# Adaptive-norm transformer block: Fourier, attention and gating branches, convolutional FFN

A Trainium2 kernel in Tile, and a series of changes to it. Each change is traced through the code, then its result is given.

The kernel streams packed weights from DRAM into three `raw` buffers and splits most chunks into high and low F32R parts, those that go through `split_w` in the three-slot tags `whi` and `wlo`. `proj_a` and `proj_b` accumulate matmuls over these parts into PSUM tiles of tag `acc`, and evacuation functions copy, activate or multiply the sums into SBUF. Calls of `weights` also step background generators: `bg["jobs"]` builds modulation rows and columns, and `bg["jobs2"]` runs the attention heads. The branch outputs overwrite `rb_hi` and `rb_lo`, are gated and projected into `x2`, and a gated feed-forward network then adds to `x2`. The framework derives every semaphore from the recorded reads and writes, and a tile takes its slot at its first write, after every access to the earlier holder.

## The inputs

The reference program's inputs, by name, type and shape:

~~~text
x: float32 [1, 256, 2048]
c: float32 [1, 2048]
ctx: float32 [1, 256, 2048]
c_ctx: float32 [2048]
ada_w: float32 [1, 2048, 12288]
ada_b: float32 [1, 12288]
norm1_w: float32 [1, 2048]
norm2_w: float32 [1, 2048]
w_in: float32 [1, 2048, 10752]
na_rpb: float32 [1, 8, 15, 31]
gmlp_norm_w: float32 [1, 512]
gmlp_ws: float32 [1, 4, 128, 128]
gmlp_bs: float32 [1, 4, 128]
w_f_out: float32 [1, 512, 2048]
w_na_out: float32 [1, 1024, 2048]
w_c_out: float32 [1, 512, 2048]
w_o: float32 [1, 2048, 2048]
ffn_up: float32 [1, 2048, 11264]
ffn_conv_w: float32 [1, 3, 5632]
ffn_conv_b: float32 [1, 5632]
ffn_down: float32 [1, 5632, 2048]
final_norm_w: float32 [2048]
~~~

## The kernel

This version passes the check below.

~~~python
from contextlib import ExitStack
import concourse.bass as bass
import concourse.tile as tile
from concourse import mybir
from concourse._compat import with_exitstack
from concourse.masks import make_identity
F32 = mybir.dt.float32
F32R = mybir.dt.float32r
AF = mybir.ActivationFunctionType
ALU = mybir.AluOpType
AX = mybir.AxisListType
PSUM = bass.MemoryType.PSUM
P = 128
D = 2048
KT = D // P
T = 256
NT = T // P
NH = 8
FF = 5632
FT = FF // P
CH = [12, 12, 10, 10]
RAWN = 3072
NRAW = 336
NB = D // 512
EPS = 1e-6
KH = 6
RAW_BUFS = 3
WK_BUFS = 3
T2K = 6
T1K = 3
A2K = 4
ACC = 4
MISC = 2
ATT_STEP = 2
HID_BUFS = 15
AHEAD = 3
SCALE = float(P) ** -0.5
@with_exitstack
def block_kernel(ctx: ExitStack, tc: tile.TileContext, a: dict):
    nc = tc.nc
    act, dve, pe = nc.scalar, nc.vector, nc.tensor
    const = ctx.enter_context(tc.tile_pool(name="const", bufs=1))
    rawp = ctx.enter_context(tc.tile_pool(name="rawp", bufs=RAW_BUFS))
    spl = ctx.enter_context(tc.tile_pool(name="spl", bufs=3))
    tmp = ctx.enter_context(tc.tile_pool(name="tmp", bufs=T2K))
    small = ctx.enter_context(tc.tile_pool(name="small", bufs=4))
    pp = {}
    def psum_phase(name, **bufs):
        if pp:
            pp["stack"].close()
        pp["stack"] = ExitStack()
        pp["pool"] = pp["stack"].enter_context(tc.tile_pool(name="ps_" + name, bufs=1, space=PSUM))
        pp["bufs"] = bufs
    def psum(tag="acc"):
        return pp["pool"].tile([P, 512], F32, name="ps_" + tag, tag=tag, bufs=pp["bufs"][tag])
    def t2k():
        return tmp.tile([P, 512], F32, name="t2k", tag="t2k")
    def t1k(tag="t1k", bufs=T1K):
        return tmp.tile([P, T], F32, name=tag, tag=tag, bufs=bufs)
    stream = a["stream"]
    cur = {"raw": None, "n": 0, "off": RAWN}
    def chunk(n, *key):
        if cur["off"] + n > RAWN:
            cur["raw"] = rawp.tile([P, RAWN], F32, name="raw", tag="raw")
            nc.sync.dma_start(cur["raw"], a["w"][cur["n"]])
            cur["n"] += 1
            cur["off"] = 0
        o = cur["off"]
        cur["off"] += n
        stream.append((cur["n"] - 1, o, n) + key)
        return cur["raw"][:, o:o + n]
    def split(src, hi, lo):
        act.copy(hi, src)
        dve.tensor_tensor(lo, src, hi.bitcast(F32), op=ALU.subtract)
    def split_w(src, n):
        hi = spl.tile([P, 1024], F32R, name="whi", tag="whi")
        lo = spl.tile([P, 1024], F32R, name="wlo", tag="wlo")
        split(src, hi[:, :n], lo[:, :n])
        return hi, lo
    def mm3(out, l_hi, l_lo, r_hi, r_lo, start, stop):
        pe.matmul(out, l_hi, r_hi, start=start, stop=False)
        pe.matmul(out, l_hi, r_lo, start=False, stop=False)
        pe.matmul(out, l_lo, r_hi, start=False, stop=stop)
    ident = const.tile([P, P], F32, name="ident")
    make_identity(nc, ident)
    ones = const.tile([P, P], F32, name="ones")
    nc.gpsimd.memset(ones, 1.0)
    eps = const.tile([P, 1], F32, name="eps")
    nc.gpsimd.memset(eps, EPS)
    def load_const(name, shape):
        t = const.tile(shape, F32, name=name + "_sb")
        nc.gpsimd.dma_start(t, a[name])
        return t
    cc = load_const("cc", [P, KT, 2])
    sel = load_const("sel", [4, 2])
    adab = load_const("adab", [P, 4, KT, 2])
    nw = load_const("nw", [P, 2, KT, 2])
    convs = load_const("convs", [P, FT, 4])
    bst = load_const("bst", [P, 4])
    sc = const.tile([P, KT, 2], F32, name="sc")
    act.activation(sc, cc, AF.Silu)
    cst = const.tile([P, KT, 4], F32R, name="cst")
    act.copy(cst[:, :, 0:2], sc)
    dve.tensor_tensor(cst[:, :, 2:4], sc, cst[:, :, 0:2].bitcast(F32), op=ALU.subtract)
    rb_pool = ctx.enter_context(tc.tile_pool(name="rb", bufs=1, side="left"))
    rb_hi = rb_pool.tile([P, KT, T], F32R, name="rb_hi")
    rb_lo = rb_pool.tile([P, KT, T], F32R, name="rb_lo")
    ra_stack = ExitStack()
    ra_pool = ra_stack.enter_context(tc.tile_pool(name="ra", bufs=1, side="right"))
    ra_hi = ra_pool.tile([P, KT, T], F32R, name="ra_hi")
    ra_lo = ra_pool.tile([P, KT, T], F32R, name="ra_lo")
    x_stack = ExitStack()
    xp = x_stack.enter_context(tc.tile_pool(name="xp", bufs=1))
    xs = xp.tile([P, KT, 512], F32, name="xs")
    for i in range(4):
        nc.sync.dma_start(xs[:, 4 * i:4 * i + 4, :], a["xct"][:, 4 * i:4 * i + 4, :])
    psum_phase("in", acc=KH, misc=8 - KH)
    ssq = psum("misc")
    for k in range(KT):
        sq = t2k()
        act.activation(sq, xs[:, k, :], AF.Square)
        pe.matmul(ssq, ones, sq, start=(k == 0), stop=(k == KT - 1))
    rstd_x = xp.tile([P, 512], F32, name="rstd_x")
    act.activation(rstd_x, ssq, AF.Sqrt, bias=eps, scale=1.0 / D)
    dve.reciprocal(rstd_x, rstd_x)
    wkp = x_stack.enter_context(tc.tile_pool(name="wkp", bufs=WK_BUFS))
    kps = [psum() for _ in range(KH)]
    halves = ((ra_hi, ra_lo), (rb_hi, rb_lo))
    for g in range(8):
        pm = psum("misc")
        for c in range(8):
            hi, lo = split_w(chunk(1024, "ada_e", g, c), 1024)
            for j in range(2):
                kk = c * 2 + j
                pe.matmul(pm[0:4], cst[:, kk, :], hi[:, j * 512:(j + 1) * 512], start=(kk == 0), stop=False)
                pe.matmul(pm[0:4], cst[:, kk, :], lo[:, j * 512:(j + 1) * 512], start=False, stop=(kk == KT - 1))
        rows = t2k()
        act.copy(rows[0:4], pm[0:4])
        pc = psum("misc")
        for j in range(4):
            pe.matmul(pc[:, 2 * j:2 * j + 2], rows[0:4, j * P:(j + 1) * P], sel, start=True, stop=True)
        mod = small.tile([P, 8], F32, name="mod", tag="mod")
        ks = slice(2 * g, 2 * g + 2)
        dve.tensor_tensor(mod[:, 0:4], pc[:, 0:4], adab[:, 0, ks, :].rearrange("p k b -> p (k b)"), op=ALU.add)
        dve.tensor_tensor(mod[:, 4:8], pc[:, 4:8], adab[:, 1, ks, :].rearrange("p k b -> p (k b)"), op=ALU.add)
        dve.scalar_tensor_tensor(mod[:, 4:8], mod[:, 4:8], 1.0, nw[:, 0, ks, :].rearrange("p k b -> p (k b)"),
                                 op0=ALU.add, op1=ALU.mult)
        for j in range(2):
            k = 2 * g + j
            xn = t2k()
            dve.tensor_tensor(xn, xs[:, k, :], rstd_x, op=ALU.mult)
            h = t2k()
            for s, (r_hi, r_lo) in enumerate(halves):
                act.activation(h[:, s * T:(s + 1) * T], xn[:, s * T:(s + 1) * T], AF.Identity,
                               bias=mod[:, 2 * j + s:2 * j + s + 1], scale=mod[:, 4 + 2 * j + s:5 + 2 * j + s])
                split(h[:, s * T:(s + 1) * T], r_hi[:, k, :], r_lo[:, k, :])
            hi = wkp.tile([P, KH * P], F32R, name="wk_hi", tag="wk_hi")
            lo = wkp.tile([P, KH * P], F32R, name="wk_lo", tag="wk_lo")
            split(chunk(KH * P, "wk6", k), hi, lo)
            for h_ in range(KH):
                for s, (r_hi, r_lo) in enumerate(halves):
                    out = kps[h_][:, s * T:(s + 1) * T]
                    st = (k == 0 and s == 0)
                    en = (k == KT - 1 and s == 1)
                    w_hi = hi[:, h_ * P:(h_ + 1) * P]
                    w_lo = lo[:, h_ * P:(h_ + 1) * P]
                    pe.matmul(out, w_hi, r_hi[:, k, :], start=st, stop=False, skip_group_check=True)
                    pe.matmul(out, w_hi, r_lo[:, k, :], start=False, stop=False, skip_group_check=True)
                    pe.matmul(out, w_lo, r_hi[:, k, :], start=False, stop=en, skip_group_check=True)
    x_stack.close()
    att_stack = ExitStack()
    attp = att_stack.enter_context(tc.tile_pool(name="attp", bufs=1, side="left"))
    kT = attp.tile([P, NH, 512], F32, name="kT")
    v = attp.tile([P, 4, NH * P], F32, name="v")
    for h_ in range(KH):
        act.copy(kT[:, h_, :], kps[h_])
    psum_phase("mix", acc=ACC, misc=MISC, att=8 - ACC - MISC)
    dft_n = attp.tile([P, NT, 512], F32, name="dft_n")
    nc.gpsimd.dma_start(dft_n, a["dft_n"])
    dft_h = attp.tile([P, 2, P], F32, name="dft_h")
    nc.gpsimd.dma_start(dft_h, a["dft_h"])
    gnw = attp.tile([P, 512], F32, name="gnw")
    nc.gpsimd.dma_start(gnw, a["gnw"])
    wst = attp.tile([P, 4, P], F32, name="wst")
    nc.gpsimd.dma_start(wst, a["wst"])
    streams = ((ra_hi, ra_lo), (rb_hi, rb_lo))
    bg = {"jobs": [], "jobs2": [], "every": 2, "count": 0}
    def weights(n, *key):
        hi, lo = split_w(chunk(n, *key), n)
        bg["count"] += 1
        for _ in range(ATT_STEP):
            if bg["jobs2"]:
                try:
                    next(bg["jobs2"][0])
                except StopIteration:
                    bg["jobs2"].pop(0)
        if bg["jobs"] and bg["count"] % bg["every"] == 0:
            try:
                next(bg["jobs"][0])
            except StopIteration:
                bg["jobs"].pop(0)
        return hi, lo
    def finish_bg():
        for job in bg["jobs"]:
            for _ in job:
                pass
        bg["jobs"] = []
    def proj_b(key, ncol, strs, evac):
        nt = ncol // P
        outs = [[psum() for _ in strs] for _ in range(nt)]
        step = 1024 // ncol
        for c in range(KT // step):
            hi, lo = weights(1024, *key, c)
            for kk in range(step):
                k = c * step + kk
                for j in range(nt):
                    o = kk * ncol + j * P
                    for s, (r_hi, r_lo) in enumerate(strs):
                        mm3(outs[j][s][:, 0:T], hi[:, o:o + P], lo[:, o:o + P], r_hi[:, k, :], r_lo[:, k, :],
                            k == 0, k == KT - 1)
        for j in range(nt):
            for s in range(len(strs)):
                evac(j, s, outs[j][s])
    def proj_a(key, nk, lhs, ntt, evac):
        outs = [psum() for _ in range(ntt)]
        for c in range(nk // 2):
            hi, lo = weights(1024, *key, c)
            for kk in range(2):
                k = 2 * c + kk
                for t in range(ntt):
                    l_hi, l_lo = lhs(k, t)
                    mm3(outs[t], l_hi, l_lo, hi[:, kk * 512:(kk + 1) * 512], lo[:, kk * 512:(kk + 1) * 512],
                        k == 0, k == nk - 1)
        for t in range(ntt):
            evac(t, outs[t])
    def lhs_of(hi, lo):
        return lambda k, t: (hi[:, k, t * P:(t + 1) * P], lo[:, k, t * P:(t + 1) * P])
    lhs_h = lhs_of(ra_hi, ra_lo)
    lhs_hc = lhs_of(rb_hi, rb_lo)
    def lhs_all(k, t):
        return lhs_h(k, t) if t < NT else lhs_hc(k, t - NT)
    def ev_k(j, s, o):
        act.copy(kT[:, KH + j, s * T:(s + 1) * T], o[:, 0:T])
    def ada_sum(blk):
        acc = tmp.tile([P, 512], F32, name="acc", tag="acc", bufs=2)
        for c in range(8):
            w = chunk(1024, "ada_l", blk, c)
            for kk in range(2):
                k = c * 2 + kk
                if k == 0:
                    dve.tensor_scalar(acc, w[:, 0:512], sc[:, 0, 0:1], None, op0=ALU.mult)
                else:
                    dve.scalar_tensor_tensor(acc, w[:, kk * 512:(kk + 1) * 512], sc[:, k, 0:1], acc,
                                             op0=ALU.mult, op1=ALU.add)
            if c < 7:
                yield None
        yield acc
    def ada_row(dst, blk, brow):
        for acc in ada_sum(blk):
            if acc is None:
                yield
        br = t2k()[0:1]
        nc.gpsimd.dma_start(br, a["adab_rows"][brow])
        o = psum("misc")
        pe.matmul(o, ones, acc, start=True, stop=False)
        pe.matmul(o, ones[0:1, :], br, start=False, stop=True)
        act.copy(dst(), o)
        yield
    mod2 = const.tile([P, 2, KT], F32, name="mod2")
    def ada_col(which, blk, b):
        for acc in ada_sum(blk):
            if acc is None:
                yield
        o = psum("misc")
        for j in range(4):
            pe.matmul(o[:, j:j + 1], acc[:, j * P:(j + 1) * P], ones[:, 0:1], start=True, stop=True)
        dst = mod2[:, which, 4 * b:4 * b + 4]
        dve.tensor_tensor(dst, o[:, 0:4], adab[:, 2 + which, 4 * b:4 * b + 4, 0], op=ALU.add)
        if which == 1:
            dve.scalar_tensor_tensor(dst, dst, 1.0, nw[:, 1, 4 * b:4 * b + 4, 0], op0=ALU.add, op1=ALU.mult)
        yield
    gt = {}
    for b in range(NB):
        bg["jobs"].append(ada_col(0, 4 + b, b))
    for b in range(NB):
        bg["jobs"].append(ada_col(1, 8 + b, b))
    for b in range(NB):
        bg["jobs"].append(ada_row(lambda b=b: gt["g1"][:, b * 512:(b + 1) * 512], b, b))
    proj_b(("wk2",), 2 * P, streams, ev_k)
    for nb in range(2):
        def ev_v(t, o, nb=nb):
            act.copy(v[:, t, nb * 512:(nb + 1) * 512], o)
        proj_a(("wv", nb), KT, lhs_all, 4, ev_v)
    qT = attp.tile([P, NH, T], F32, name="qT")
    for b in range(4):
        def ev_q(j, s, o, b=b):
            act.activation(qT[:, 2 * b + j, :], o[:, 0:T], AF.Copy, scale=SCALE)
        proj_b(("wq", b), 2 * P, streams[0:1], ev_q)
    def a2k():
        return attp.tile([P, 512], F32, name="a2k", tag="a2k", bufs=A2K)
    def head(h_):
        pT = []
        for t in range(NT):
            bias = attp.tile([P, T], F32, name="bias", tag="bias", bufs=2)
            nc.gpsimd.dma_start(bias, a["bias"][h_, t])
            s_ = psum("att")
            pe.matmul(s_, qT[:, h_, t * P:(t + 1) * P], kT[:, h_, :], start=True, stop=True)
            dve.tensor_tensor(s_[:, 0:T], s_[:, 0:T], bias, op=ALU.add)
            nmax = small.tile([P, 1], F32, name="nmax", tag="nmax")
            dve.reduce_max(nmax, s_, axis=AX.X, negate=True)
            e = a2k()
            den = small.tile([P, 1], F32, name="den", tag="den")
            act.activation(e, s_, AF.Exp, bias=nmax, scale=1.0, accum_out=den)
            dve.reciprocal(den, den)
            dve.tensor_scalar(e, e, den, None, op0=ALU.mult)
            yield
            tp = psum("att")
            for j in range(4):
                pe.transpose(tp[:, j * P:(j + 1) * P], e[:, j * P:(j + 1) * P], ident)
            pT.append(a2k())
            dve.tensor_copy(pT[t], tp)
            yield
        o = psum("att")
        for t in range(NT):
            for j in range(4):
                pe.matmul(o[:, t * P:(t + 1) * P], v[:, j, h_ * P:(h_ + 1) * P], pT[t][:, j * P:(j + 1) * P],
                          start=(j == 0), stop=(j == 3))
        split(o[:, 0:T], rb_hi[:, 4 + h_, :], rb_lo[:, 4 + h_, :])
    def heads():
        for h_ in range(NH):
            for _ in head(h_):
                yield
            yield
    bg["jobs2"] = [heads()]
    f_sb = [None, None]
    def ev_f(t, o):
        f_sb[t] = t2k()
        act.copy(f_sb[t], o)
    proj_a(("wf",), KT, lhs_h, NT, ev_f)
    for g in range(4):
        o = psum("misc")
        for t in range(NT):
            pe.matmul(o, f_sb[t][:, g * P:(g + 1) * P], dft_n[:, t, :], start=(t == 0), stop=(t == NT - 1))
        ab = t2k()
        act.copy(ab, o)
        y = psum("misc")
        pe.matmul(y[:, 0:T], dft_h[:, 0, :], ab[:, 0:T], start=True, stop=False)
        pe.matmul(y[:, 0:T], dft_h[:, 1, :], ab[:, T:2 * T], start=False, stop=True)
        split(y[:, 0:T], rb_hi[:, g, :], rb_lo[:, g, :])
    u = [None, None]
    vz = [None, None]
    def ev_u(t, o):
        u[t] = t2k()
        act.activation(u[t], o, AF.Gelu)
    def ev_vz(t, o):
        vz[t] = t2k()
        act.activation(vz[t], o, AF.Gelu)
    proj_a(("wz", 1), KT, lhs_h, NT, ev_vz)
    proj_a(("wz", 0), KT, lhs_h, NT, ev_u)
    for t in range(NT):
        st = small.tile([P, 4, 6], F32, name="st", tag="st")
        ag = small.tile([P, 4, 2], F32, name="ag", tag="ag")
        sd = small.tile([P, 4], F32, name="sd", tag="sd")
        for g in range(4):
            dve.bn_stats(st[:, g, :], vz[t][:, g * P:(g + 1) * P])
            dve.bn_aggr(ag[:, g, :], st[:, g, :])
        act.activation(sd, ag[:, :, 1], AF.Sqrt, bias=eps, scale=1.0)
        dve.reciprocal(sd, sd)
        for g in range(4):
            dve.tensor_scalar(vz[t][:, g * P:(g + 1) * P], vz[t][:, g * P:(g + 1) * P], ag[:, g, 0:1], sd[:, g:g + 1],
                              op0=ALU.subtract, op1=ALU.mult)
        dve.tensor_tensor(vz[t], vz[t], gnw, op=ALU.mult)
        sp = psum("misc")
        for g in range(4):
            pe.matmul(sp[:, g * P:(g + 1) * P], wst[:, g, :], vz[t][:, g * P:(g + 1) * P], start=True, stop=True)
        for g in range(4):
            dve.scalar_tensor_tensor(u[t][:, g * P:(g + 1) * P], sp[:, g * P:(g + 1) * P], bst[:, g:g + 1],
                                     u[t][:, g * P:(g + 1) * P], op0=ALU.add, op1=ALU.mult)
        tp = psum("misc")
        for g in range(4):
            pe.transpose(tp[:, g * P:(g + 1) * P], u[t][:, g * P:(g + 1) * P], ident)
        split(tp.rearrange("p (g t) -> p g t", g=4), rb_hi[:, 12:16, t * P:(t + 1) * P], rb_lo[:, 12:16, t * P:(t + 1) * P])
    for job in bg["jobs2"]:
        for _ in job:
            pass
    bg["jobs2"] = []
    att_stack.close()
    g1_stack = ExitStack()
    g1p = g1_stack.enter_context(tc.tile_pool(name="g1p", bufs=1, side="left"))
    g1 = gt["g1"] = g1p.tile([P, D], F32, name="g1")
    m_stack = ExitStack()
    mp = m_stack.enter_context(tc.tile_pool(name="mp", bufs=1, side="left"))
    m_hi = mp.tile([P, KT, T], F32R, name="m_hi")
    m_lo = mp.tile([P, KT, T], F32R, name="m_lo")
    lhs_b = lhs_of(rb_hi, rb_lo)
    for nb in range(NB):
        gate = {}
        for br in range(3):
            def ev_g(t, o, br=br):
                gate[br, t] = t2k()
                act.activation(gate[br, t], o, AF.Sigmoid)
            proj_a(("wg", nb, br), KT, lhs_h, NT, ev_g)
            base, n = ((0, 4), (4, 8), (12, 4))[br]
            def ev_b(t, o, br=br):
                dve.tensor_tensor(gate[br, t], gate[br, t], o, op=ALU.mult)
                if br > 0:
                    dve.tensor_tensor(gate[0, t], gate[0, t], gate[br, t], op=ALU.add)
            proj_a(("wbr", nb, br), n, lambda k, t, base=base: lhs_b(base + k, t), NT, ev_b)
        for t in range(NT):
            tp = psum("misc")
            for j in range(4):
                pe.transpose(tp[:, j * P:(j + 1) * P], gate[0, t][:, j * P:(j + 1) * P], ident)
            split(tp.rearrange("p (g t) -> p g t", g=4), m_hi[:, 4 * nb:4 * nb + 4, t * P:(t + 1) * P],
                  m_lo[:, 4 * nb:4 * nb + 4, t * P:(t + 1) * P])
    ra_stack.close()
    fp = ctx.enter_context(tc.tile_pool(name="fp", bufs=1, side="right"))
    x2 = fp.tile([P, NT, D], F32, name="x2")
    nc.sync.dma_start(x2, a["x_tok"])
    ss2 = fp.tile([P, NT, NB], F32, name="ss2")
    lhs_m = lhs_of(m_hi, m_lo)
    for nb in range(NB):
        def ev_o(t, o, nb=nb):
            cs = slice(nb * 512, (nb + 1) * 512)
            w = t2k()
            dve.tensor_tensor(w, o, g1[:, cs], op=ALU.mult)
            dve.tensor_tensor(x2[:, t, cs], x2[:, t, cs], w, op=ALU.add)
            act.activation(w, x2[:, t, cs], AF.Square, accum_out=ss2[:, t, nb:nb + 1])
        proj_a(("wo", nb), KT, lhs_m, NT, ev_o)
    finish_bg()
    m_stack.close()
    g1_stack.close()
    def rstd_of(parts):
        r = small.tile([P, 1], F32, name="rstd", tag="rstd")
        dve.reduce_sum(r, parts, axis=AX.X)
        act.activation(r, r, AF.Sqrt, bias=eps, scale=1.0 / D)
        dve.reciprocal(r, r)
        return r
    rs = [rstd_of(ss2[:, t, :]) for t in range(NT)]
    for b in range(NB):
        xn = [t2k() for _ in range(NT)]
        for t in range(NT):
            dve.tensor_scalar(xn[t], x2[:, t, b * 512:(b + 1) * 512], rs[t], None, op0=ALU.mult)
        for jj in range(2):
            tp = psum("misc")
            for j in range(2):
                for t in range(NT):
                    pe.transpose(tp[:, j * T + t * P:j * T + (t + 1) * P],
                                 xn[t][:, (2 * jj + j) * P:(2 * jj + j + 1) * P], ident)
            for j in range(2):
                k = 4 * b + 2 * jj + j
                h2 = t1k()
                dve.tensor_scalar(h2, tp[:, j * T:(j + 1) * T], mod2[:, 1, k:k + 1], mod2[:, 0, k:k + 1],
                                  op0=ALU.mult, op1=ALU.add)
                split(h2, rb_hi[:, k, :], rb_lo[:, k, :])
    psum_phase("ffn", acc=7, misc=1)
    g2 = fp.tile([P, D], F32, name="g2")
    hidp = ctx.enter_context(tc.tile_pool(name="hidp", bufs=HID_BUFS, side="left"))
    for b in range(NB):
        bg["jobs"].append(ada_row(lambda b=b: g2[:, b * 512:(b + 1) * 512], 12 + b, 4 + b))
    hids = [[] for _ in CH]
    def up(c, i0, i1):
        hid = hids[c]
        for i in range(i0, i1):
            ft = sum(CH[:c]) + i
            outs = [psum(), psum()]
            for q in range(4):
                hi, lo = weights(1024, "wup", ft, q)
                for kk in range(4):
                    k = 4 * q + kk
                    for j in range(2):
                        o = kk * 256 + j * P
                        mm3(outs[j][:, 0:T], hi[:, o:o + P], lo[:, o:o + P], rb_hi[:, k, :], rb_lo[:, k, :],
                            k == 0, k == KT - 1)
            pa, pg = outs
            y = t1k()
            act.activation(y, pa[:, 0:T], AF.Identity, bias=convs[:, ft, 3:4], scale=convs[:, ft, 1:2])
            dve.scalar_tensor_tensor(y[:, 1:T], pa[:, 0:T - 1], convs[:, ft, 0:1], y[:, 1:T], op0=ALU.mult, op1=ALU.add)
            dve.scalar_tensor_tensor(y[:, 0:T - 1], pa[:, 1:T], convs[:, ft, 2:3], y[:, 0:T - 1], op0=ALU.mult, op1=ALU.add)
            act.activation(y, y, AF.Silu)
            dve.tensor_tensor(y, y, pg[:, 0:T], op=ALU.mult)
            h_hi = hidp.tile([P, T], F32R, name="hid_hi", tag="hid_hi")
            h_lo = hidp.tile([P, T], F32R, name="hid_lo", tag="hid_lo")
            split(y, h_hi, h_lo)
            hid.append((h_hi, h_lo))
    fin = fp.tile([P, NT, NB], F32, name="fin")
    def down(c, hid):
        n = CH[c]
        last = c == len(CH) - 1
        def lhs(k, t):
            return hid[k][0][:, t * P:(t + 1) * P], hid[k][1][:, t * P:(t + 1) * P]
        for nb in range(NB):
            def ev_d(t, o, nb=nb):
                cs = slice(nb * 512, (nb + 1) * 512)
                w = t2k()
                dve.tensor_tensor(w, o, g2[:, cs], op=ALU.mult)
                dve.tensor_tensor(x2[:, t, cs], x2[:, t, cs], w, op=ALU.add)
                if last:
                    act.activation(w, x2[:, t, cs], AF.Square, accum_out=fin[:, t, nb:nb + 1])
            proj_a(("wdn", sum(CH[:c]), nb), n, lhs, NT, ev_d)
    bg["every"] = 2
    up(0, 0, CH[0])
    finish_bg()
    for c in range(len(CH)):
        if c + 1 < len(CH):
            up(c + 1, 0, AHEAD)
        down(c, hids[c])
        if c + 1 < len(CH):
            up(c + 1, AHEAD, CH[c + 1])
    pp["stack"].close()
    fnw = rawp.tile([P, RAWN], F32, name="raw", tag="raw")
    nc.sync.dma_start(fnw[:, 0:D], a["fnw"])
    assert cur["n"] <= NRAW, cur["n"]
    rf = [rstd_of(fin[:, t, :]) for t in range(NT)]
    for t in range(NT):
        for nb in range(NB):
            cs = slice(nb * 512, (nb + 1) * 512)
            o = t2k()
            dve.scalar_tensor_tensor(o, x2[:, t, cs], rf[t], fnw[:, cs], op0=ALU.mult, op1=ALU.mult)
            nc.sync.dma_start(a["out"][t * P:(t + 1) * P, cs], o)
def _host_layout(inp):
    import numpy as np
    f32 = np.float32
    A = {}
    g = {k: np.asarray(v) for k, v in inp.items()}
    def chan(w, n=KT):
        return w.reshape(n, P).T
    def kblk(w):
        K = w.shape[0] // P
        return w.reshape(K, P, -1).transpose(1, 0, 2).reshape(P, -1)
    x, ctx = g["x"][0], g["ctx"][0]
    xt = x.T.reshape(KT, P, T).transpose(1, 0, 2)
    ct = ctx.T.reshape(KT, P, T).transpose(1, 0, 2)
    A["xct"] = np.concatenate([xt, ct], axis=2)
    A["x_tok"] = x.reshape(NT, P, D).transpose(1, 0, 2)
    A["cc"] = np.stack([chan(g["c"][0]), chan(g["c_ctx"])], axis=2)
    A["sel"] = np.array([[1, 0], [0, 1], [1, 0], [0, 1]], f32)
    ab = g["ada_b"][0].reshape(6, D)
    A["adab"] = np.stack([np.stack([chan(ab[i])] * 2, axis=2) for i in (0, 1, 3, 4)], axis=1)
    A["adab_rows"] = np.concatenate([ab[2].reshape(NB, 1, 512), ab[5].reshape(NB, 1, 512)], axis=0)
    A["nw"] = np.stack([np.stack([chan(w)] * 2, axis=2) for w in (g["norm1_w"][0], g["norm2_w"][0])], axis=1)
    cw, cb = g["ffn_conv_w"][0], g["ffn_conv_b"][0]
    A["convs"] = np.stack([chan(cw[0], FT), chan(cw[1], FT), chan(cw[2], FT), chan(cb, FT)], axis=2)
    A["bst"] = g["gmlp_bs"][0].T
    A["wst"] = g["gmlp_ws"][0].transpose(2, 0, 1)
    A["gnw"] = np.broadcast_to(g["gmlp_norm_w"][0], (P, 512))
    A["fnw"] = np.broadcast_to(g["final_norm_w"], (P, D))
    n = np.arange(T)
    an = 2 * np.pi * ((n[:, None] * n[None, :]) % T) / T
    dn = np.concatenate([np.cos(an), np.sin(an)], axis=1) * float(T) ** -0.5
    A["dft_n"] = dn.astype(f32).reshape(NT, P, 512).transpose(1, 0, 2)
    n = np.arange(P)
    ah = 2 * np.pi * ((n[:, None] * n[None, :]) % P) / P
    A["dft_h"] = np.stack([np.cos(ah), -np.sin(ah)], axis=1) * float(P) ** -0.5
    rpb = g["na_rpb"][0]
    col = np.arange(64)
    cs = np.clip(col - 8, 0, 48)
    inside = (col[None, :] >= cs[:, None]) & (col[None, :] < cs[:, None] + 16)
    dc = np.clip(col[None, :] - col[:, None] + 15, 0, 30)
    r = np.arange(4)
    dr = r[None, :] - r[:, None] + 7
    b = rpb[:, dr[:, None, :, None], dc[None, :, None, :]]
    b = np.where(inside[None, None, :, None, :], b, f32(-1e30))
    A["bias"] = b.reshape(NH, NT, P, T)
    return {k: np.ascontiguousarray(v, dtype=f32) for k, v in A.items()}
def _host_stream(inp, stream):
    import numpy as np
    g = {k: np.asarray(v) for k, v in inp.items()}
    ada, w_in, up, down, wo = (g[k][0] for k in ("ada_w", "w_in", "ffn_up", "ffn_down", "w_o"))
    branch = [g[k][0] for k in ("w_f_out", "w_na_out", "w_c_out")]
    def take(w, k0, nk, c0, nc_):
        return w[k0 * P:(k0 + nk) * P, c0:c0 + nc_].reshape(nk, P, nc_).transpose(1, 0, 2)
    def two(w, k0, nk, c0, c1, nc_):
        return np.stack([take(w, k0, nk, c0, nc_), take(w, k0, nk, c1, nc_)], axis=2)
    def piece(name, *i):
        if name == "ada_e":
            return two(ada, 2 * i[1], 2, 256 * i[0], D + 256 * i[0], 256)
        if name == "ada_l":
            return take(ada, 2 * i[1], 2, 2 * D + 512 * i[0], 512)
        if name == "wk6":
            return take(w_in, i[0], 1, 1536, KH * P)
        if name == "wk2":
            return take(w_in, 4 * i[0], 4, 1536 + KH * P, 256)
        if name == "wq":
            return take(w_in, 4 * i[1], 4, 512 + 256 * i[0], 256)
        if name == "wv":
            return take(w_in, 2 * i[1], 2, 2560 + 512 * i[0], 512)
        if name == "wf":
            return take(w_in, 2 * i[0], 2, 0, 512)
        if name == "wz":
            return take(w_in, 2 * i[1], 2, 3584 + 512 * i[0], 512)
        if name == "wg":
            return take(w_in, 2 * i[2], 2, 4608 + D * i[1] + 512 * i[0], 512)
        if name == "wbr":
            return take(branch[i[1]], 2 * i[2], 2, 512 * i[0], 512)
        if name == "wo":
            return take(wo, 2 * i[1], 2, 512 * i[0], 512)
        if name == "wup":
            return two(up, 4 * i[1], 4, P * i[0], FF + P * i[0], P)
        if name == "wdn":
            return take(down, i[0] + 2 * i[2], 2, 512 * i[1], 512)
        raise KeyError(name)
    w = np.zeros((NRAW, P, RAWN), np.float32)
    for raw, off, n, *key in stream:
        w[raw, :, off:off + n] = piece(*key).reshape(P, n)
    return w
def kernel(**inputs):
    import concourse.bacc as _bacc
    from concourse.bass_utils import run_bass_kernel_spmd as _run
    arrays = _host_layout(inputs)
    nc = _bacc.Bacc("TRN2", target_bir_lowering=False, num_devices=1)
    aps, feed = {}, {}
    for name, arr in arrays.items():
        feed[f"in_{name}"] = arr
        aps[name] = nc.dram_tensor(f"in_{name}", arr.shape, F32, kind="ExternalInput").ap()
    aps["out"] = nc.dram_tensor("out_dram", (T, D), F32, kind="ExternalOutput").ap()
    aps["w"] = nc.dram_tensor("in_w", (NRAW, P, RAWN), F32, kind="ExternalInput").ap()
    aps["stream"] = []
    with tile.TileContext(nc) as tc:
        block_kernel(tc, aps)
    feed["in_w"] = _host_stream(inputs, aps["stream"])
    r = _run(nc, [feed], core_ids=[0])
    return r.results[0]["out_dram"].reshape(1, T, D)
~~~

## The check

Each version is built for the chip and then run in the instruction-level simulator with its race detector on. The run must end, and the outputs must be finite and agree with the reference within bounds. A version can fail by a data race (a PSUM bank conflict among them), a semaphore race, a deadlock, NaN or inf, wrong values, a read of memory that it has not written, or a refusal by the build. The simulator fills memory that was never written with NaN and refuses most reads of bytes that still belong to an earlier tile. Tile gives a tile its slot at its first write; tiles of one tag take their slots in the order in which the code first writes them, while other ready work may be reordered; a deadlock over slots is found when the kernel is built.

## Change 1, to the kernel above

~~~diff
--- before.py
+++ after.py
@@ -376,14 +376,10 @@
         for g in range(4):
             dve.scalar_tensor_tensor(u[t][:, g * P:(g + 1) * P], sp[:, g * P:(g + 1) * P], bst[:, g:g + 1],
                                      u[t][:, g * P:(g + 1) * P], op0=ALU.add, op1=ALU.mult)
-        tp = psum("misc")
+        tp = psum()
         for g in range(4):
             pe.transpose(tp[:, g * P:(g + 1) * P], u[t][:, g * P:(g + 1) * P], ident)
         split(tp.rearrange("p (g t) -> p g t", g=4), rb_hi[:, 12:16, t * P:(t + 1) * P], rb_lo[:, 12:16, t * P:(t + 1) * P])
-    for job in bg["jobs2"]:
-        for _ in job:
-            pass
-    bg["jobs2"] = []
     att_stack.close()
     g1_stack = ExitStack()
     g1p = g1_stack.enter_context(tc.tile_pool(name="g1p", bufs=1, side="left"))
@@ -407,7 +403,7 @@
                     dve.tensor_tensor(gate[0, t], gate[0, t], gate[br, t], op=ALU.add)
             proj_a(("wbr", nb, br), n, lambda k, t, base=base: lhs_b(base + k, t), NT, ev_b)
         for t in range(NT):
-            tp = psum("misc")
+            tp = psum()
             for j in range(4):
                 pe.transpose(tp[:, j * P:(j + 1) * P], gate[0, t][:, j * P:(j + 1) * P], ident)
             split(tp.rearrange("p (g t) -> p g t", g=4), m_hi[:, 4 * nb:4 * nb + 4, t * P:(t + 1) * P],
~~~

The change takes two transpose tiles `tp` from `acc` instead of `misc` and deletes the loop that ran `bg["jobs2"]` to its end before `att_stack.close()`. Two things are to be checked: whether the `weights` calls of `wf` and `wz` step `heads()` through all eight heads before `att_stack.close()`, and whether each `tp` finds an `acc` slot that its earlier holder gives up without waiting on `tp`.

`head` yields four times, twice for each of `NT = 2`, and `heads` yields once more after the head's last `split`. One head therefore takes five steps and eight heads take 40. `wf` and the two `wz` projections make 8 + 8 + 8 = 24 `weights` calls, each doing `ATT_STEP = 2` steps, which is 48. Step 40, in call 20, writes the last head's slices, and step 41 raises `StopIteration` and pops the job. The deleted loop had an empty list to walk.

In `acc`, the gating `tp` tiles follow two tiles of `wz` 1 and two of `wz` 0. Those four are released by the Gelu reads in `ev_vz` and `ev_u`, which need matmuls and `t2k` slots but no `tp`. The two `split` reads then release `tp`.

The gate `tp` tiles follow the `wg` and `wbr` tiles of `br` 2. The sigmoid in `ev_g` and the multiply in `ev_b` free those, again without reading `tp`. The next `wg` tiles come later in the tag, so no holder waits on them.

Verdict: it passes the check.

Result: the version passed the check.

## Change 2, to the kernel above

~~~diff
--- before.py
+++ after.py
@@ -343,7 +343,7 @@
             pe.matmul(o, f_sb[t][:, g * P:(g + 1) * P], dft_n[:, t, :], start=(t == 0), stop=(t == NT - 1))
         ab = t2k()
         act.copy(ab, o)
-        y = psum("misc")
+        y = psum()
         pe.matmul(y[:, 0:T], dft_h[:, 0, :], ab[:, 0:T], start=True, stop=False)
         pe.matmul(y[:, 0:T], dft_h[:, 1, :], ab[:, T:2 * T], start=False, stop=True)
         split(y[:, 0:T], rb_hi[:, g, :], rb_lo[:, g, :])
@@ -370,7 +370,7 @@
             dve.tensor_scalar(vz[t][:, g * P:(g + 1) * P], vz[t][:, g * P:(g + 1) * P], ag[:, g, 0:1], sd[:, g:g + 1],
                               op0=ALU.subtract, op1=ALU.mult)
         dve.tensor_tensor(vz[t], vz[t], gnw, op=ALU.mult)
-        sp = psum("misc")
+        sp = psum()
         for g in range(4):
             pe.matmul(sp[:, g * P:(g + 1) * P], wst[:, g, :], vz[t][:, g * P:(g + 1) * P], start=True, stop=True)
         for g in range(4):
~~~

The change takes the PSUM tiles `y`, of the Fourier branch, and `sp`, of the gating branch, from tag `acc` instead of `misc`. Two things are to be checked: whether each `y` obtains an `acc` slot whose earlier holder is released without depending on `y`, and whether `sp` is first written only after `ev_vz` or `ev_u` has read the projection tile whose slot it takes.

In code order tag `acc` now receives two tiles of each `wq`, two of `wf`, four `y`, two of each `wz`, then two `sp`. The `wq` and `wf` tiles are released by `ev_q` and `ev_f`, which write `qT` and `f_sb`. The first `y` needs `ab`, which comes from `o` in `misc` and so from `f_sb`. Those evacuations read nothing of `y`. Each `y` is itself released by the two reads of its `split` into `rb_hi[:, g, :]` and `rb_lo[:, g, :]`, which need no later `acc` tile. So each `y` gets one of the four slots in turn.

The four `wz` tiles can fill `acc`. Each has one reader, the Gelu in `ev_vz` or `ev_u`, and a slot changes hands only after that read. The matmuls into `sp` also read `vz[t]`, which `ev_vz` wrote and the normalisation rewrote. The Gelus need `t2k` slots, and `vz` and `u` together hold four of six. `sp` is released by the `scalar_tensor_tensor` calls into `u[t]`, and the `wg` tiles queue after both `sp`.

Verdict: it passes the check.

Result: the version passed the check.

## Change 3, to the kernel above

~~~diff
--- before.py
+++ after.py
@@ -477,6 +477,9 @@
             dve.scalar_tensor_tensor(y[:, 1:T], pa[:, 0:T - 1], convs[:, ft, 0:1], y[:, 1:T], op0=ALU.mult, op1=ALU.add)
             dve.scalar_tensor_tensor(y[:, 0:T - 1], pa[:, 1:T], convs[:, ft, 2:3], y[:, 0:T - 1], op0=ALU.mult, op1=ALU.add)
             act.activation(y, y, AF.Silu)
+            if ft == FT - 1:
+                warm = small.tile([P, 1], F32, name="warm", tag="warm", bufs=1)
+                act.activation(warm, y[:, 0:1], AF.Sqrt, bias=1.0)
             dve.tensor_tensor(y, y, pg[:, 0:T], op=ALU.mult)
             h_hi = hidp.tile([P, T], F32R, name="hid_hi", tag="hid_hi")
             h_lo = hidp.tile([P, T], F32R, name="hid_lo", tag="hid_lo")
@@ -497,9 +500,7 @@
                 if last:
                     act.activation(w, x2[:, t, cs], AF.Square, accum_out=fin[:, t, nb:nb + 1])
             proj_a(("wdn", sum(CH[:c]), nb), n, lhs, NT, ev_d)
-    bg["every"] = 2
     up(0, 0, CH[0])
-    finish_bg()
     for c in range(len(CH)):
         if c + 1 < len(CH):
             up(c + 1, 0, AHEAD)
@@ -508,7 +509,7 @@
             up(c + 1, AHEAD, CH[c + 1])
     pp["stack"].close()
     fnw = rawp.tile([P, RAWN], F32, name="raw", tag="raw")
-    nc.sync.dma_start(fnw[:, 0:D], a["fnw"])
+    nc.gpsimd.dma_start(fnw[:, 0:D], a["fnw"])
     assert cur["n"] <= NRAW, cur["n"]
     rf = [rstd_of(fin[:, t, :]) for t in range(NT)]
     for t in range(NT):
~~~

The change adds a one-column `Sqrt` into `warm`, drops the `bg["every"]` assignment and the `finish_bg()` call after `up(0, 0, CH[0])`, and loads `fnw` from the gpsimd queue. Two things are to be checked: whether each 512-column slice of `g2` is written before the first `ev_d` that reads it, and whether the `fnw` load waits for the last readers of its `raw` slot.

`bg["every"]` is 2 from its creation, so the dropped assignment changed nothing. An `ada_row` writes its `g2` slice on its eighth step and ends on its ninth, so the four slices are written at steps 8, 17, 26 and 35. The earlier projections make 220 `weights` calls, an even number, so these steps fall at feed-forward calls 16, 34, 52 and 70.

`up(0, 0, CH[0])` makes calls 1-48, `up(1, 0, AHEAD)` 49-60, and `down(0, ...)` 61-84 with six per `nb`. Slices 0 to 2 are written before `down` starts. Slice 3 is written at call 70, inside `nb` 1, while its `ev_d` follows call 84. Every read follows its write.

`fnw` takes a slot of tag `raw`, whose earlier holder is released after its load and all its `split` or `ada_sum` readers. The load waits on those from whichever queue issues it. `warm` runs once, at `ft` 43, and reads `y` before the in-place multiply. Silu stays above -0.3, so the root's argument is positive.

Verdict: it passes the check.

Result: the version passed the check.
